# A change to a kernel

A Trainium2 kernel in Tile for eight cores. Each change is traced through the code before it is run; then its result is given, and at the end why.

## The inputs

From the reference program:

~~~python
D_MODEL = 1024
BATCH = 1
SEQ = 1024
DEPTH = 2
N_A = DEPTH // 2
N_B = DEPTH - N_A
HEAD_DIM = 64
N_HEADS = D_MODEL // HEAD_DIM
N_META = 16
BLOCK = 128
PAD = BLOCK - N_META
D_DECAY_LORA = max(32, int(round(1.8 * D_MODEL ** 0.5 / 32)) * 32)
D_AAA_LORA = max(32, int(round(1.8 * D_MODEL ** 0.5 / 32)) * 32)
D_MV_LORA = max(32, int(round(1.3 * D_MODEL ** 0.5 / 32)) * 32)
D_GATE_LORA = max(32, int(round(0.6 * D_MODEL ** 0.8 / 32)) * 32)
D_FF = int(math.ceil(8 * D_MODEL / 3 / 256)) * 256
CONV_WIDTH = 3
GN_EPS = 64e-5
RMS_EPS = 1e-6
kernel_name = "yoco_rwkv7_stickbreaking_hybrid"
~~~

The reference program's inputs, by name, type and shape, before any split over the cores:

~~~text
x: bfloat16 [1, 1024, 1024]
meta_tokens: bfloat16 [16, 1024]
norm_mix_g: bfloat16 [2, 1024]
norm_ffn_g: bfloat16 [2, 1024]
ffn_up: bfloat16 [2, 1024, 5632]
ffn_conv_w: bfloat16 [2, 3, 5632]
ffn_conv_b: bfloat16 [2, 5632]
ffn_down: bfloat16 [2, 2816, 1024]
rw_mix: bfloat16 [1, 6, 1024]
rw_wr: bfloat16 [1, 1024, 1024]
rw_wk: bfloat16 [1, 1024, 1024]
rw_wv: bfloat16 [1, 1024, 1024]
rw_wo: bfloat16 [1, 1024, 1024]
rw_w0: bfloat16 [1, 1024]
rw_w1: bfloat16 [1, 1024, 64]
rw_w2: bfloat16 [1, 64, 1024]
rw_a0: bfloat16 [1, 1024]
rw_a1: bfloat16 [1, 1024, 64]
rw_a2: bfloat16 [1, 64, 1024]
rw_g1: bfloat16 [1, 1024, 160]
rw_g2: bfloat16 [1, 160, 1024]
rw_kk: bfloat16 [1, 1024]
rw_ka: bfloat16 [1, 1024]
rw_rk: bfloat16 [1, 16, 64]
rw_lnx_g: bfloat16 [1, 1024]
rw_lnx_b: bfloat16 [1, 1024]
rw_v0: bfloat16 [0, 1024]
rw_v1: bfloat16 [0, 1024, 32]
rw_v2: bfloat16 [0, 32, 1024]
kv_norm_g: bfloat16 [1024]
sb_wk: bfloat16 [1024, 1024]
sb_wv: bfloat16 [1024, 1024]
sb_wq: bfloat16 [1, 1024, 1024]
sb_wo: bfloat16 [1, 1024, 1024]
final_norm_g: bfloat16 [1024]
~~~

## The kernel

This version passes the check below. Parts that the changes do not touch are left out, as marked.

~~~python
from contextlib import ExitStack
import numpy as np
import concourse.bass as bass
from concourse import mybir
from concourse.kernels.custom_comms.mesh import tile_mesh_alltoall_device
from concourse.libnrt import PhysicalAddress, get_dma_mask_from_physical, logical_to_physical_core_id
AF = mybir.ActivationFunctionType
OP = mybir.AluOpType
BF = mybir.dt.bfloat16
HF = mybir.dt.float16
F32 = mybir.dt.float32
G8 = [list(range(8))]
L, D, NM, T, NC_ = 1040, 1024, 16, 130, 8
E0 = T + 4
E1 = T + 2
FF, F2 = 2816, 5632
C = 64
NCH = 17
LP = NCH * C
NPAIR = 9
LN2 = float(np.log(2.0))
GN_EPS, RMS_EPS = 64e-5, 1e-6
def input_shard_spec():
    ax = ("core_a", "core_b", "hbm")
    return {
        "rw_kk": (None, ax),
        "rw_ka": (None, ax),
        "rw_rk": (None, ax, None),
        "rw_lnx_g": (None, ax),
        "rw_lnx_b": (None, ax),
    }
# ... lines 32 to 50 left out
def kernel(tc, ins, outs):
    nc = tc.nc
    V, A, P, PE = nc.vector, nc.scalar, nc.gpsimd, nc.tensor
# ... lines 54 to 56 left out
    def evac(out, in_):
        flip[0] ^= 1
        if flip[0]:
            A.copy(out, in_)
        else:
            V.tensor_copy(out, in_)
# ... lines 63 to 66 left out
    with cpool as cp, wpool as wp:
        def slab_rows(w2d, k0, n=4, gate=None, gate_fn=None):
            t = wp.tile([128, 4, 1024], BF, name="slab", tag="slab")
            if gate is not None:
                (gate_fn or P.tensor_copy)(t[0:1, 0, 0:1], gate)
            nc.sync.dma_start(out=t[:, 0:n, :], in_=w2d[k0 * 128:(k0 + n) * 128, :].rearrange("(k p) n -> p k n", p=128))
            return t
        def slab_cols(w2d, c0, gate=None):
            t = wp.tile([128, 8, 512], BF, name="slabc", tag="slab")
            if gate is not None:
                P.tensor_copy(t[0:1, 0, 0:1], gate)
            nc.sync.dma_start(out=t[:], in_=w2d[:, c0:c0 + 512].rearrange("(k p) n -> p k n", p=128))
            return t
        def two(w2d, gate=None, gate_fn=None):
            return [slab_rows(w2d, 0, gate=gate, gate_fn=gate_fn), slab_rows(w2d, 4)]
        def ksl(slabs, kt, m):
            return slabs[kt // 4][:, kt % 4, m * 128:(m + 1) * 128]
        cst = cp.tile([128, cnp.shape[1]], HF, name="cst")
        A.dma_start(out=cst[:, 0:128], in_=cdram[:, 0:128])
        A.preload_act_table_set("natural_log_exp_and_others")
        def cc(name):
            o, n = coff[name]
            return cst[:, o:o + n]
        ident = cc("ident")
        identb = cp.tile([128, 128], BF, name="identb")
        V.tensor_copy(identb[:], ident)
        ones = cp.tile([128, 128], BF, name="ones")
        V.memset(ones[:], 1.0)
        mb = cp.tile([128, E0], BF, name="mb")
        V.memset(mb[:], 1.0)
        V.memset(mb[:, 0:2], 0.0)
        epsr = cp.tile([128, 1], F32, name="epsr")
        V.memset(epsr[:], RMS_EPS)
        epsg = cp.tile([128, 1], F32, name="epsg")
        V.memset(epsg[:], GN_EPS)
        bkk = cp.tile([128, 1], F32, name="bkk")
        V.memset(bkk[:], 10.0 * LN2)
        H = cp.tile([128, 8, E0], F32, name="H")
        VT = cp.tile([128, 112], F32, name="VT")
        CV = [cp.tile([128, 4, 44], F32, name=f"CV{i}") for i in range(2)]
        YG = cp.tile([128, 4 + LP], HF, name="YG")
# ... lines 108 to 111 left out
        for nme in "kvrg":
            rcv[nme] = rp.tile([128, LP], HF, name=f"r_{nme}")
            P.memset(rcv[nme][:, L:LP], 0.0)
        rwa = rp.tile([128, 2, LP], HF, name="r_wa")
# ... lines 116 to 118 left out
        AR = p1.tile([128, 2, LP], BF, name="AR")
        ARc = AR[:].rearrange("p a (c s) -> p a c s", s=C)
        PP = p1.tile([128, NCH, C + 1], F32, name="PP")
        aF = p1.tile([128, NCH, C], HF, name="aF")
        bt = p1.tile([128, NCH, C], BF, name="bt")
        kt = p1.tile([128, NCH, C], BF, name="kt")
        bh = p1.tile([128, NCH, C], HF, name="bh")
        kh = p1.tile([128, NCH, C], HF, name="kh")
        bvb = p1.tile([128, LP], HF, name="bvb")
        SS = p1.tile([128, NCH + 1, C], HF, name="SS")
# ... lines 129 to 133 left out
        ET = mybir.EngineType
        with tc.sbuf_pool(name="p0", bufs=1) as sp, tc.psum_pool(name="q0", bufs=8) as pp, tc.manual_schedule(engines={ET.PE, ET.Activation, ET.DVE, ET.SP}):
            def bank(dt=F32):
                return pp.tile([128, 512 if dt is F32 else 1024], dt, name="bk", tag="bk")
            xa = sp.tile([128, 1024], BF, name="xa")
            xm = sp.tile([22, 1024], BF, name="xm")
            offx = nc.s_assert_within(pid * T - 20 * s1, 0, 890, skip_runtime_bounds_check_because="core 0 starts at 0, core 7 at 890")
            xin = ins["x"][0]
            vA = sp.tile([64, 128], BF, name="vA")
            vB = p1.tile([32, 128], BF, name="vB")
            vC = sp.tile([5, 128], BF, name="vC")
# ... lines 145 to 149 left out
            w1t = sp.tile([128, 8, 64], BF, name="w1t")
            a1t = sp.tile([128, 8, 64], BF, name="a1t")
            g1t = sp.tile([128, 8, 160], BF, name="g1t")
            w2t = sp.tile([65, 1024], BF, name="w2t")
            a2t = sp.tile([65, 1024], BF, name="a2t")
# ... lines 155 to 160 left out
            def vec(t, nm, r0, n):
                nc.sync.dma_start(out=t[r0:r0 + n, :], in_=ins[nm][:].flatten().rearrange("(r p) -> r p", p=128))
# ... lines 163 to 175 left out
            vt = sp.tile([128, 64], F32, name="vt")
            vtb = sp.tile([128, 64], BF, name="vtb")
# ... lines 178 to 180 left out
            sq = sp.tile([128, 1024], BF, name="sq")
            ss = sp.tile([128, 2], F32, name="ss")
            V.memset(ss[:], 1.0)
            A.activation(sq[:], xa[:], AF.Square, accum_out=ss[:, 0:1])
            nm_ = sp.tile([22, 1024], HF, name="nm_")
            V.scalar_tensor_tensor(nm_[:], xm[:], 1.0, xm[:], OP.mult, OP.mult, accum_out=ss[0:22, 1:2])
            rs = sp.tile([128, 2], F32, name="rs")
            A.activation(rs[:], ss[:], AF.Ln, scale=1.0 / D, bias=epsr[:])
            A.activation(rs[:], rs[:], AF.Exp, scale=-0.5)
            na = sp.tile([128, 1024], HF, name="na")
            V.tensor_scalar(na[:], xa[:], rs[:, 0:1], None, OP.mult)
            V.tensor_scalar(nm_[:], xm[:], rs[0:22, 1:2], None, OP.mult)
            def vb(i, n, k=8):
                return vtb[:, i:i + k].unsqueeze(2).to_broadcast([128, k, n])
            xpn = sp.tile([128, 8, 154], HF, name="xpn")
# ... lines 196 to 212 left out
            xpr = sp.tile([128, 8, 154], BF, name="xpr")
# ... lines 214 to 225 left out
            ng = sp.tile([128, 8, T], HF, name="ng")
            dx = sp.tile([128, 8, T], HF, name="dx")
            V.tensor_copy(ng[:], xpn[:, :, bass.ds(off + 4, T)])
            V.tensor_tensor(dx[:], xpn[:, :, bass.ds(off + 3, T)], ng[:], OP.subtract)
            def mix_tile():
                return sp.tile([128, 8, T], HF, name="mx", tag="mx", bufs=4)
            def mixed_v(i):
                m = mix_tile()
                for k in range(8):
                    V.scalar_tensor_tensor(m[:, k, :], dx[:, k, :], vt[:, 16 + 8 * i + k:17 + 8 * i + k], ng[:, k, :], OP.mult, OP.add)
                return m
            def mixed_a(i):
                m = mix_tile()
                for k in range(8):
                    A.activation(m[:, k, :], dx[:, k, :], AF.Copy, scale=vt[:, 16 + 8 * i + k:17 + 8 * i + k])
                V.tensor_tensor(m[:], m[:], ng[:], OP.add)
                return m
            def mixed_p(i):
                m = mix_tile()
                P.tensor_tensor(m[:], dx[:], vb(16 + 8 * i, T), OP.mult)
                P.tensor_tensor(m[:], m[:], ng[:], OP.add)
                return m
            sndt = [wp.tile([128, 4096], HF, name="slabh", tag="slab") for _ in range(2)]
# ... lines 249 to 253 left out
            def a2a(nme):
                tile_mesh_alltoall_device(tc, by8(rcv[nme]), snd[nme], replica_groups=G8)
# ... lines 256 to 264 left out
            tw = sp.tile([65, T], HF, name="tw")
            ta = sp.tile([65, T], HF, name="ta")
# ... lines 267 to 271 left out
            for ia, (nme, w2, tt, sc) in enumerate((("w", w2t, tw, -0.5 * float(np.exp(-0.5))), ("a", a2t, ta, -0.5))):
                tmp = sp.tile([128, 8, T], F32, name="tmp", bufs=2)
# ... lines 274 to 282 left out
            def proj(dst, slabs, src, g0=0, g1=3):
                for g in range(g0, g1):
                    m0, n = 3 * g, min(3, 8 - 3 * g)
                    b = bank()
                    for j in range(n):
                        for k in range(8):
                            PE.matmul(b[:, j * T:(j + 1) * T], ksl(slabs, k, m0 + j), src[:, k, :], start=(k == 0), stop=(k == 7))
                    A.copy(dst[:, m0:m0 + n, :], b[:, 0:n * T].rearrange("p (m t) -> p m t", m=n))
# ... lines 291 to 303 left out
            gs = wp.tile([128, 4096], BF, name="slabg", tag="slab")
            g2a, g2b = gs[:, 0:1024], gs[0:32, 1024:2048]
            cvr = gs[0:88, 2048:2560].rearrange("p (l a t) -> p l a t", l=2, a=2)
            tg1 = p1.tile([128, T], HF, name="tg1")
            tg2 = p1.tile([32, T], HF, name="tg2")
# ... lines 309 to 328 left out
            cum = wp.tile([128, 2048], F32, name="slabf", tag="slab")[:, 0:LP]
            Pinv = wp.tile([128, 2048], F32, name="slabf", tag="slab")[:, 0:LP].rearrange("p (c s) -> p c s", s=C)
            rn = wp.tile([128, 2048], F32, name="slabf", tag="slab")[:, 0:LP]
            hb = wp.tile([128, 4096], HF, name="slabh", tag="slab")
# ... lines 333 to 339 left out
            k2 = wp.tile([128, 4096], HF, name="slabh", tag="slab")[:, 0:LP].rearrange("p (c s) -> p c s", s=C)
            k2f = k2.rearrange("p c s -> p (c s)")
            kam = sp.tile([128, 2], F32, name="kam")
# ... lines 343 to 355 left out
            def keys1(lo, hi):
                V.scalar_tensor_tensor(kknf[:, lo:hi], rcv["k"][:, lo:hi], kkv, rn[:, lo:hi], OP.mult, OP.mult)
                hl = min(hi, L)
                V.tensor_tensor(nbf[:, lo:hl], kknf[:, lo:hl], rwa[:, 1, lo:hl], OP.mult)
            def keys2(lo, hi):
                c0, c1 = lo // C, hi // C
                V.tensor_tensor(aF[:, c0:c1], kkn[:, c0:c1], PP[:, c0:c1, 0:C], OP.mult)
                A.copy(ARc[:, 0, c0:c1], aF[:, c0:c1])
                V.tensor_tensor(bt[:, c0:c1], nb[:, c0:c1], Pinv[:, c0:c1], OP.mult)
                V.tensor_tensor(kt[:, c0:c1], k2[:, c0:c1], Pinv[:, c0:c1], OP.mult)
            def keys3(lo, hi):
                c0, c1 = lo // C, hi // C
                V.tensor_tensor(ARc[:, 1, c0:c1], rv["r"][:, c0:c1], PP[:, c0:c1, 1:C + 1], OP.mult)
            def keys4(lo, hi):
                c0, c1 = lo // C, hi // C
                V.tensor_tensor(bh[:, c0:c1], nb[:, c0:c1], Ph[:, c0:c1], OP.mult)
                V.tensor_tensor(kh[:, c0:c1], k2[:, c0:c1], Ph[:, c0:c1], OP.mult)
# ... lines 373 to 386 left out
            brk = p1.tile([128, 128], HF, name="brk")
            mones = p1.tile([128, 128], HF, name="mones")
            cen = p1.tile([128, 128], HF, name="cen")
            gl = p1.tile([128, LP], HF, name="gl")
            bog = p1.tile([128, LP], HF, name="bog")
# ... lines 392 to 394 left out
            def gate():
                for g in range(3):
                    m0, n = 3 * g, min(3, 8 - 3 * g)
                    b = b1()
                    for j in range(n):
                        PE.matmul(b[:, j * T:(j + 1) * T], g2a[:, (m0 + j) * 128:(m0 + j + 1) * 128], tg1[:], start=True, stop=False)
                        PE.matmul(b[:, j * T:(j + 1) * T], g2b[:, (m0 + j) * 128:(m0 + j + 1) * 128], tg2[:], start=False, stop=True)
                    A.copy(snd["g"][:, m0:m0 + n, :], b[:, 0:n * T].rearrange("p (m t) -> p m t", m=n))
                    yield
                a2a("g")
                wo0.extend(two(ins["rw_wo"][0], rcv["g"][0:1, 0:1]))
                yield
# ... lines 407 to 429 left out
        with ExitStack():
# ... lines 431 to 433 left out
            with tc.sbuf_pool(name="p1b", bufs=5) as st, tc.psum_pool(name="q1b", bufs=8) as pp:
                def b1(dt=F32):
                    return pp.tile([128, 512 if dt is F32 else 1024], dt, name="b1", tag="b1")
                load = {"A": 0.0, "V": 0.0}
                def ev(out, in_, cols):
                    ca, cv = load["A"] + cols * 0.83 + 60, load["V"] + cols * 1.04 + 65
                    if ca <= cv:
                        load["A"] = ca
                        A.copy(out, in_)
                    else:
                        load["V"] = cv
                        V.tensor_copy(out, in_)
                def mm(out, l, r, start=False):
                    PE.matmul(out, l, r, start=start, stop=True, skip_group_check=True)
                hsl = [slice(64 * h, 64 * h + 64) for h in range(2)]
                def scan_chunk(c, QG):
                    j = c % 2
                    b = b1()
                    for h in range(2):
                        mm(b[hsl[h], 0:64], ident[hsl[h], hsl[h]], QG[hsl[h], j, 2, :], True)
                    for h in range(2):
                        mm(b[hsl[h], 0:64], QG[hsl[h], j, 0, :], SS[hsl[h], c, :])
                    V.scalar_tensor_tensor(SS[:, c + 1, :], SS[:, c, :], PP[:, c, C:C + 1], b[:, 0:64], OP.mult, OP.add)
                    load["V"] += 200
                fin = ((0, 512), (512, 384), (896, 192))
                def bonus(g):
                    o, n = fin[g]
                    bb = b1()
                    PE.matmul(bb[:, 0:n], brk[:], bvb[:, o:o + n], start=True, stop=True)
                    bo = st.tile([128, 512], HF, name="bo", bufs=1)
                    V.tensor_tensor(bo[:, 0:n], bb[:, 0:n], rcv["v"][:, o:o + n], OP.mult)
                    V.scalar_tensor_tensor(bog[:, o:o + n], bo[:, 0:n], lbv, rcv["g"][:, o:o + n], OP.add, OP.mult)
                    load["V"] += 2 * n
                    yield
                def finish(g, y):
# ... lines 469 to 471 left out
                    y2 = st.tile([128, 512], BF, name="y2", bufs=2)
                    A.activation(y2[:, 0:n], yc[:, 0:n], AF.Square)
                    yg = st.tile([128, 512], HF, name="yg", bufs=2)
# ... lines 475 to 478 left out
                    rs2 = st.tile([128, 512], F32, name="rs2", bufs=2)
                    A.activation(rs2[:, 0:n], va[:, 0:n], AF.Ln, bias=epsg[:])
                    rs3 = st.tile([128, 512], HF, name="rs3", bufs=2)
# ... lines 482 to 486 left out
                def pair(p):
# ... lines 488 to 491 left out
                    MK = st.tile([128, 2, 5, 64], HF, name="MK", bufs=9)
# ... lines 493 to 506 left out
                    def np_tile():
                        b = b1()
                        return b[:, 0:384].rearrange("p (h a t) -> p h a t", h=2, a=3), st.tile([128, 2, 3, 64], HF, name="NP", bufs=14)
# ... lines 510 to 520 left out
                    for it in range(1, 5):
# ... lines 522 to 533 left out
                        if it == 3:
                            TM = st.tile([128, 2, 4, 64], HF, name="TM", bufs=6)
# ... lines 536 to 545 left out
                    TX = st.tile([128, 2, 2, 64], HF, name="TX", bufs=6)
                    UW = st.tile([128, 2, 128], HF, name="UW", bufs=6)
                    QG = st.tile([128, 2, 4, 64], HF, name="QG", bufs=8)
# ... lines 549 to 565 left out
                    for i in range(6):
                        if nch == 1 and i in (0, 2, 3):
                            continue
                        for d in range(2):
                            for c in range(nch):
                                hs, rs_ = hsl[c ^ d], hsl[c]
                                U, W = UW[rs_, d, 0:64], UW[rs_, d, 64:128]
                                TMi = lambda a: TM[rs_, d, a, :]
                                l, r, o = ((W, TMi(2), 0), (W, MK[rs_, d, 1, :], 1), (TMi(2), U, 2), (TMi(3), TMi(0), 2), (U, MK[rs_, d, 1, :], 3), (TMi(0), MK[rs_, d, 3, :], 3))[i]
                                mm(bc[c][hs, 64 * o:64 * o + 64], l, r, i == 0 or (nch == 1 and i == 1))
                    for c in range(nch):
                        if nch == 2:
                            ev(QG[:, c].rearrange("p a t -> p (a t)"), bc[c][:, 0:256], 256)
                        else:
                            for o in (1, 3):
                                ev(QG[:, c, o, :], bc[c][:, 64 * o:64 * o + 64], 64)
                    yield
                    ready[p] = post(p, n, nch, QG)
                    qgs[p] = QG
                def scan():
                    for c in range(NCH - 1):
                        while c // 2 not in qgs:
                            yield
                        scan_chunk(c, qgs[c // 2])
                        scanned[0] = c + 1
                        yield
                def post(p, n, nch, QG):
                    yield
                    g = 0 if p < 4 else 1 if p < 7 else 2
                    if ys[g] is None:
                        ys[g] = st.tile([128, 512], HF, name="ysb", bufs=3)
                    b = b1()
                    o = (p - (0, 4, 7)[g]) * 128
                    for j in range(nch):
                        tt = slice(128 * p + 64 * j, 128 * p + 64 * j + 64)
                        for h in range(2):
                            mm(b[hsl[h], 64 * j:64 * j + 64], SS[hsl[h], 2 * p + j, :], QG[hsl[h], j, 1, :], j == 0)
                        for h in range(2):
                            mm(b[hsl[h], 64 * j:64 * j + 64], SS[hsl[h], 2 * p + j, :], AR[hsl[h], 1, tt])
                    V.tensor_tensor(ys[g][:, o:o + n].rearrange("p (a t) -> p a t", t=64), b[:, 0:n].rearrange("p (a t) -> p a t", t=64), QG[:, 0:nch, 3, :], OP.add)
                    load["V"] += 200
                    if p in (3, 6, 8):
                        yield
                        yield from finish(g, ys[g])
                ready, qgs, scanned = {}, {}, [0]
                order = list(range(NPAIR))
                scn = scan()
                live, tick, done, tail = [], 0, 0, []
                while live or order or done < NPAIR or tail:
                    if order:
                        live.append(pair(order.pop(0)))
                    if tick == 0:
                        live.append(prep())
                        live.append(gate())
                    if tick in (11, 13, 15):
                        live.append(bonus((tick - 11) // 2))
                    tick += 1
                    gens = list(live)
                    half = (len(gens) + 1) // 2
                    for part in (gens[:half], gens[half:]):
                        next(scn, None)
                        for gen in part:
                            if next(gen, "end") == "end":
                                live.remove(gen)
                    if done in ready and scanned[0] >= min(2 * done + 2, NCH - 1):
                        tail.append(ready.pop(done))
                        done += 1
                    for gen in list(tail):
                        if next(gen, "end") == "end":
                            tail.remove(gen)
        p1stack.close()
        rstack.close()
        def a2a_tokens(sp, bank, src_ap, ne, name):
            wb = bank()
            for _ in range(9):
                PE.matmul(wb[:, 0:3 * ne], ones[:], src_ap[:, 0:3, :], start=True, stop=True)
            r = sp.tile([128, 8, ne], HF, name="rcv" + name)
            tile_mesh_alltoall_device(tc, r[:], src_ap, replica_groups=G8)
            return r
        def windows(buf, start, ne):
            a = buf[:, start:start + ne].unsqueeze(1).to_broadcast([128, 8, ne])
            return bass.AP(a.tensor, a.offset, [a.ap[0], [T, 8], [1, ne]])
        def add_proj(sp, bank, slabs, src, hv, ne):
            for g in range(3):
                m0, n = 3 * g, min(3, 8 - 3 * g)
                b = bank()
                for j in range(n):
                    for k in range(8):
                        PE.matmul(b[:, j * ne:(j + 1) * ne], ksl(slabs, k, m0 + j), src[:, k, :], start=(k == 0), stop=(k == 7))
                V.tensor_tensor(hv[:, m0:m0 + n, :], hv[:, m0:m0 + n, :], b[:, 0:n * ne].rearrange("p (m t) -> p m t", m=n), OP.add)
        def rstd(sp, bank, hv, ne, warm=0, keep=None, inv=None):
            b = bank()
            sq = sp.tile([128, 8, E0], BF, name="sqn")
            for k0, k1 in ((0, 3), (3, 6), (6, 8)):
                A.activation(sq[:, k0:k1, 0:ne], hv[:, k0:k1, :], AF.Square)
                for k in range(k0, k1):
                    PE.matmul(b[:, 0:ne], ones[:], sq[:, k, 0:ne], start=(k == 0), stop=(k == 7))
            wb = bank() if warm else None
            for _ in range(warm):
                PE.matmul(wb[:, 0:3 * ne], ones[:], sq[:, 0:3, 0:ne], start=True, stop=True)
            r = keep if keep is not None else sp.tile([128, E0], F32, name="rstd")
            lg = inv if inv is not None else r
            A.activation(lg[:, 0:ne], b[:, 0:ne], AF.Ln, scale=1.0 / D, bias=epsr[:])
            A.activation(r[:, 0:ne], lg[:, 0:ne], AF.Exp, scale=-0.5)
            if inv is not None:
                A.activation(inv[:, 0:ne], lg[:, 0:ne], AF.Exp, scale=0.5)
            return r
        def prescaled(sp, hv, gi, ne, name):
            t = sp.tile([128, 8, ne], F32, name=name)
            for k in range(8):
                V.tensor_scalar(t[:, k, :], hv[:, k, :], VT[:, gi + k:gi + k + 1], None, OP.mult)
            return t
        def normed(out, hg, r, ne):
            for k in (0, 2, 4, 6):
                V.tensor_tensor(out[:, k:k + 2, :], hg[:, k:k + 2, :], r[:, 0:ne].unsqueeze(1).to_broadcast([128, 2, ne]), OP.mult)
        fw = {}
        def ffn_loads(lay, n0=0, n1=17, gate=None):
            up, dn = ins["ffn_up"][lay], ins["ffn_down"][lay]
            cb, dsl = fw.setdefault(lay, ({}, {}))
            for n, i in list(enumerate((0, 5, 6, "d0", 1, 7, "d1", 2, 8, "d2", 3, 9, "d3", 4, 10, "d4", "d5")))[n0:n1]:
                gt = gate if n < 10 else None
                if isinstance(i, int):
                    cb[i] = slab_cols(up, 512 * i, gt)
                else:
                    j = int(i[1])
                    dsl[j] = slab_rows(dn, 4 * j, min(4, 22 - 4 * j), gate=gt)
        def ffn(lay, hv, ne, mask, extra=None, idle=None):
            no = ne - 2
            if lay == 0:
                ffn_loads(0)
            cb, dsl = fw[lay]
            if extra is not None:
                extra()
            with tc.sbuf_pool(name="ff", bufs=1) as sp, tc.psum_pool(name="fq", bufs=5) as pp, tc.manual_schedule(engines={mybir.EngineType.Activation, mybir.EngineType.Pool}):
                def bank():
                    return pp.tile([128, 512], F32, name="bk", tag="bk")
                hg = prescaled(sp, hv, 16 + 8 * lay, ne, "hg")
                hb = sp.tile([128, 8, ne], BF, name="hb")
                for k0, k1 in ((0, 3), (3, 6), (6, 8)):
                    P.tensor_copy(hb[:, k0:k1, :], hg[:, k0:k1, :])
                pre = {}
                early = (0, 22, 1, 23)
                for m in early:
                    pre[m] = bank()
                r = rstd(sp, bank, hv, ne, 0, *((rlast, rinv) if lay == 0 else ()))
                for k in range(8):
                    for m in early:
                        PE.matmul(pre[m][:, 0:ne], cb[m // 4][:, k, (m % 4) * 128:(m % 4) * 128 + 128], hb[:, k, :], start=(k == 0), stop=(k == 7))
                A.preload_act_table_set("silu_and_others")
                if mask is not None:
                    V.tensor_tensor(r[:, 0:ne], r[:, 0:ne], mask, OP.mult)
                hn = sp.tile([128, 8, ne], HF, name="hn")
                normed(hn, hg, r, ne)
                act = sp.tile([128, 22, no], HF, name="act")
                acc = [pp.tile([128, 512], F32, name=f"acc{i}", bufs=1) for i in range(3)]
                w = CV[lay]
                def conv(m):
                    if m in pre:
                        b = sp.tile([128, ne], F32, name=f"u{m}")
                        V.tensor_tensor(b[:], pre[m][:, 0:ne], r[:, 0:ne], OP.mult)
                    else:
                        b = bank()
                    for k in range(0 if m not in pre else 8, 8):
                        PE.matmul(b[:, 0:ne], cb[m // 4][:, k, (m % 4) * 128:(m % 4) * 128 + 128], hn[:, k, :], start=(k == 0), stop=(k == 7))
                    t = sp.tile([128, no], F32, name="cv", bufs=8)
                    A.activation(t[:], b[:, 2:ne], AF.Identity, scale=w[:, 2, m:m + 1], bias=w[:, 3, m:m + 1])
                    V.scalar_tensor_tensor(t[:], b[:, 1:ne - 1], w[:, 1, m:m + 1], t[:], OP.mult, OP.add)
                    V.scalar_tensor_tensor(t[:], b[:, 0:no], w[:, 0, m:m + 1], t[:], OP.mult, OP.add)
                    return t
                def gated(i, tg, tv):
                    sg = sp.tile([128, no], F32, name="sg", bufs=4)
                    A.activation(sg[:], tg[:], AF.Silu)
                    V.tensor_tensor(act[:, i, :], sg[:], tv[:], OP.mult)
                def down(i):
                    for m in range(8):
                        PE.matmul(acc[m // 3][:, (m % 3) * no:(m % 3) * no + no], dsl[i // 4][:, i % 4, m * 128:(m + 1) * 128], act[:, i, :], start=(i == 0 and m % 3 == 0), stop=(i == 21), skip_group_check=True)
                hist = []
                for i in range(22):
                    if i == 4 and idle is not None:
                        idle()
                    tg = conv(i)
                    tv = conv(22 + i)
                    hist.append((i, tg, tv))
                    if i >= 1:
                        gated(*hist[i - 1])
                    if i >= 3:
                        down(i - 3)
                gated(*hist[21])
                A.preload_act_table_set("natural_log_exp_and_others")
                for i in range(19, 22):
                    down(i)
                ho = hv[:, :, 2:ne]
                for g in range(3):
                    n = min(3, 8 - 3 * g)
                    V.tensor_tensor(ho[:, 3 * g:3 * g + n, :], ho[:, 3 * g:3 * g + n, :], acc[g][:, 0:n * no].rearrange("p (m t) -> p m t", m=n), OP.add)
            return ho
        with tc.sbuf_pool(name="w0", bufs=1) as sp, tc.psum_pool(name="w0q", bufs=4) as pp:
            bank = lambda: pp.tile([128, 512], F32, name="bk", tag="bk")
            yr = a2a_tokens(sp, bank, windows(YG, 0, E0), E0, "y")
            add_proj(sp, bank, wo0, yr, H, E0)
        rstack = ExitStack()
        rp = rstack.enter_context(tc.sbuf_pool(name="rcv1", bufs=1))
        rkq = rp.tile([128, 2, L], HF, name="r1_kq")
        rcv = {"v": rp.tile([128, L], HF, name="r1_v"), "k": rkq[:, 0, :], "q": rkq[:, 1, :]}
        OG = rp.tile([128, 2 + L], HF, name="OG")
        V.memset(OG[:, 0:2], 0.0)
        rlast = rp.tile([128, E0], F32, name="rlast")
        rinv = rp.tile([128, E0], F32, name="rinv")
        skq = rp.tile([128, 2, 8, T], HF, name="skq")
        s1v = rp.tile([128, 8, T], HF, name="s1v")
        wstack = ExitStack()
        wp2 = wstack.enter_context(tc.sbuf_pool(name="wpool2", bufs=1))
        wsb = {}
        def load_qkv():
            for n, w in (("k", ins["sb_wk"]), ("q", ins["sb_wq"][0]), ("v", ins["sb_wv"])):
                wsb[n] = []
                for i in range(2):
                    t = wp2.tile([128, 4, 1024], BF, name=f"w2_{n}{i}")
                    P.tensor_copy(t[0:1, 0, 0:1], H[0:1, 7, 0:1])
                    nc.sync.dma_start(out=t[:], in_=w[i * 512:(i + 1) * 512, :].rearrange("(k p) n -> p k n", p=128))
                    wsb[n].append(t)
        h2 = ffn(0, H, E0, None, load_qkv)
        wo1 = two(ins["sb_wo"][0])
        with tc.sbuf_pool(name="qk", bufs=1) as sp, tc.psum_pool(name="qkp", bufs=7) as pp, tc.manual_schedule(engines={mybir.EngineType.Activation}):
            bank = lambda: pp.tile([128, 512], F32, name="bk", tag="bk")
            ho = h2[:, :, 2:E1]
            xkv = sp.tile([128, 8, T], HF, name="xkv")
            xq = sp.tile([128, 8, T], HF, name="xq")
            for x, gi in ((xkv, 32), (xq, 8)):
                for k in range(8):
                    V.scalar_tensor_tensor(x[:, k, :], ho[:, k, :], VT[:, gi + k:gi + k + 1], rlast[:, 4:4 + T], OP.mult, OP.mult)
            r = rstd(sp, bank, ho, T)
            A.preload_act_table_set("softplus")
            rr = sp.tile([128, T], F32, name="rr")
            V.tensor_tensor(rr[:], r[:, 0:T], rinv[:, 4:4 + T], OP.mult)
            for nme, src in (("k", xkv), ("q", xq), ("v", xkv)):
                dst = s1v if nme == "v" else skq[:, "kq".index(nme)]
                gs = [(3 * g, min(3, 8 - 3 * g)) for g in range(3)]
                bs = [bank() for _ in gs]
                todo = [(k, g) for k in range(8) for g in range(3)] if nme == "k" else [(k, g) for g in range(3) for k in range(8)]
                for k, g in todo:
                    m0, n = gs[g]
                    for j in range(n):
                        PE.matmul(bs[g][:, j * T:(j + 1) * T], ksl(wsb[nme], k, m0 + j), src[:, k, :], start=(k == 0 and j == 0), stop=(k == 7), skip_group_check=True)
                for (m0, n), b in zip(gs, bs):
                    bv = b[:, 0:n * T].rearrange("p (m t) -> p m t", m=n)
                    V.scalar_tensor_tensor(dst[:, m0:m0 + n, :], bv, 0.125 if nme == "q" else 1.0, rr[:].unsqueeze(1).to_broadcast([128, n, T]), OP.mult, OP.mult)
                if nme == "q":
                    tile_mesh_alltoall_device(tc, rkq[:].rearrange("p a (r t) -> p a r t", r=8), skq[:], "R P a S F -> S P a R F", replica_groups=G8)
                elif nme == "v":
                    tile_mesh_alltoall_device(tc, rcv["v"][:].rearrange("p (r t) -> p r t", r=8), dst[:], replica_groups=G8)
        wstack.close()
        ffn_loads(1, 0, 3, rcv["v"][0:1, 0:1])
        groups = [(0, 384), (384, 384), (768, 256)]
        hsl = [slice(64 * h, 64 * h + 64) for h in range(2)]
        nkb = 9
        tail0 = 1024
        tn = L - tail0
        lead = {g: (q0 + qn - 1) // 128 for g, (q0, qn) in enumerate(groups)}
        def mm(out, l, r, start=False):
            PE.matmul(out, l, r, start=start, stop=True, skip_group_check=True)
        with tc.sbuf_pool(name="at", bufs=1) as sp, tc.manual_schedule(engines={mybir.EngineType.Activation, mybir.EngineType.PE, mybir.EngineType.DVE, mybir.EngineType.Pool}):
            vtok = sp.tile([128, 9, 128], HF, name="vtok")
            units = {}
            zer = sp.tile([128, 512], HF, name="zer")
            V.memset(zer[:], 0.0)
            with tc.psum_pool(name="atp", bufs=3) as pp:
                ssum = sp.tile([128, 2, nkb - 1, tn], HF, name="ssum")
                tails = {}
                Dv, es, ex = {}, {}, {}
                def prefix(g, kb):
                    q0, qn = groups[g]
                    qs, n, ls, sb_ = units[g, kb]
                    first = kb == lead[g]
                    for h in range(2):
                        mm(Dv[g][:, h, qs - q0:qn], cc("nst"), sb_[:, h, :], first and (h == 0 or g < 2))
                def exponent(g, kb):
                    q0, qn = groups[g]
                    qs, n, ls, sb_ = units[g, kb]
                    es[g, kb] = e = sp.tile([128, 2, 384], F32, name="e", bufs=6)
                    V.tensor_tensor(e[:, :, 0:n], Dv[g][:, :, qs - q0:qn], ls, OP.subtract)
                def advance(g, kb):
                    q0, qn = groups[g]
                    qs, n, ls, sb_ = units[g, kb]
                    if kb > 0:
                        for h in range(2):
                            mm(Dv[g][:, h, qs - q0:qn], cc("nstc"), sb_[:, h, :])
                        prefix(g, kb - 1)
                def weights(g, kb):
                    n = units[g, kb][1]
                    ex[g, kb] = wt = sp.tile([128, 2, 384], HF, name="wt", bufs=4)
                    A.activation(wt[:, :, 0:n], es.pop((g, kb))[:, :, 0:n], AF.Exp)
                def unit(i, parts):
                    z = pp.tile([128, 2, 512], F32, name="z2")
                    off, cols = 0, []
                    for part in parts:
                        if part == "tail":
                            for h in range(2):
                                mm(z[:, h, off + 8 * tn:off + nkb * tn], zer[:, 0:128], zer[:, 0:tn], True)
                            for kb in range(nkb):
                                kn = min(128, L - 128 * kb)
                                for h in range(2):
                                    mm(z[0:kn, h, off + kb * tn:off + (kb + 1) * tn], rcv["k"][hsl[h], 128 * kb:128 * kb + kn], rcv["q"][hsl[h], tail0:L], kb == 0)
                            for h in range(2):
                                mm(z[0:tn, h, off + 8 * tn:off + nkb * tn], ident[0:tn, 0:tn], cc("nbg")[0:tn, 0:tn])
                            n = nkb * tn
                        else:
                            g, kb = part
                            q0, qn = groups[g]
                            qs = max(q0, 128 * kb)
                            n = q0 + qn - qs
                            for h in range(2):
                                mm(z[:, h, off:off + n], rcv["k"][hsl[h], 128 * kb:128 * kb + 128], rcv["q"][hsl[h], qs:qs + n], True)
                            if 128 * kb >= q0:
                                for h in range(2):
                                    mm(z[:, h, off:off + 128], ident, cc("nbg"))
                        cols.append((part, off, n))
                        off += n
                    ls = sp.tile([128, 2, off], HF, name=f"ls{i}")
                    sb_ = sp.tile([128, 2, off], HF, name=f"sb{i}")
                    s32 = sp.tile([128, 2, 512], F32, name="s32", bufs=4)
                    A.activation(s32[:, :, 0:off], z[:, :, 0:off], AF.Softplus)
                    V.tensor_tensor(ls[:], s32[:, :, 0:off], z[:, :, 0:off], OP.subtract)
                    P.tensor_copy(sb_[:], s32[:, :, 0:off])
                    for part, o, n in cols:
                        if part == "tail":
                            tails["ls"], tails["sb"] = ls[:, :, o:o + n], sb_[:, :, o:o + n].rearrange("p h (k t) -> p h k t", t=tn)
                        else:
                            g, kb = part
                            units[part] = (max(groups[g][0], 128 * kb), n, ls[:, :, o:o + n], sb_[:, :, o:o + n])
                def vt(b, g):
                    ks = range(8 * g, min(9, 8 * g + 8))
                    for k in ks:
                        n = min(128, L - 128 * k)
                        PE.transpose(b[0:n, (k % 8) * 128:(k % 8) * 128 + 128], rcv["v"][:, 128 * k:128 * k + n], ident)
                    n = 128 if g == 0 else 16
                    A.copy(vtok[0:n, ks[0]:ks[-1] + 1, :], b[0:n, 0:128 * len(ks)].rearrange("p (k c) -> p k c", c=128))
                order = [[(2, 6), (2, 5)], [(1, 3)], [(2, 7), (1, 5), "tail"], [(2, 4), (2, 3)], [(1, 4), (2, 2)], [(1, 2)], [(0, 2), (0, 1)], [(1, 1)], [(2, 1), (2, 0)], [(1, 0)], [(0, 0)]]
                ld = 3
                for i, parts in enumerate(order):
                    unit(i, parts)
                    if i == 0:
                        vb_ = [pp.tile([128, 1024], HF, name=f"vb{g}", bufs=1) for g in range(2)]
                        idle = vb_[1]
                    if i == 3:
                        vt(vb_[0], 0)
                        vt(vb_[1], 1)
                        wm = pp.tile([128, 512], F32, name="vb1", bufs=1)
                        Dv[2] = pp.tile([128, 2, 256], F32, name="vb0", bufs=1)
                    if i == 4:
                        prefix(2, 7)
                    if i in (7, 9):
                        advance(2, 7 if i == 7 else 6)
                    if i in (5, 7, 9):
                        exponent(2, 7 - (i - 5) // 2)
                    if i > 4:
                        for _ in range(1 if i < 10 else 5):
                            mm(wm[:], zer[:, 0:128], zer[:], True)
                    for _ in range(2):
                        if i > 0 and ld < 8:
                            ffn_loads(1, ld, ld + 1, rcv["v"][0:1, 0:1])
                            ld += 1
                sv, lst = tails["sb"], tails["ls"]
                P.memset(ssum[:, :, nkb - 2, :], 0.0)
                P.tensor_copy(ssum[0:tn, :, nkb - 2, :], sv[0:tn, :, nkb - 1, :])
                for kb in range(nkb - 3, -1, -1):
                    P.tensor_tensor(ssum[:, :, kb, :], ssum[:, :, kb + 1, :], sv[:, :, kb + 1, :], OP.add)
                A.preload_act_table_set("natural_log_exp_and_others")
                Dv[1] = pp.tile([128, 2, 512], F32, name="z2")
                Dv[0] = pp.tile([128, 2, 512], F32, name="z2")
                O2 = pp.tile([128, 2, 512], F32, name="z2")
                OO = [O2[:, 0, :], O2[:, 1, :]]
                DT = pp.tile([128, 512], F32, name="vb1", bufs=1)
                begun = set()
                def output(g, kb):
                    q0, qn = groups[g]
                    qs, n, ls, sb_ = units[g, kb]
                    c0 = qs - q0
                    wt = ex.pop((g, kb))
                    if g < 2:
                        for h in range(2):
                            mm(OO[g][hsl[h], c0:qn], vtok[:, kb, hsl[h]], wt[:, h, 0:n], (g, h) not in begun)
                            begun.add((g, h))
                    else:
                        for i in range(c0 // 128, 2):
                            for h in range(2):
                                mm(OO[i][hsl[h], 384:512], vtok[:, kb, hsl[h]], wt[:, h, 128 * i - c0:128 * i - c0 + 128], (i, h) not in begun)
                                begun.add((i, h))
                def tail1():
                    dv = DT[:, 0:2 * nkb * tn].rearrange("p (h k t) -> p h k t", h=2, t=tn)
                    mm(dv[:, :, 0:nkb - 1, :], cc("nst"), sv[:, :, 0:nkb - 1, :], True)
                    mm(dv[:, :, nkb - 1, :], cc("nst")[0:tn, :], sv[0:tn, :, nkb - 1, :])
                    mm(dv[:, :, 0:nkb - 1, :], cc("neg"), ssum[:])
                def tail15():
                    et = sp.tile([128, 2, nkb * tn], F32, name="et")
                    V.tensor_tensor(et[:], DT[:, 0:2 * nkb * tn].rearrange("p (h k) -> p h k", h=2), lst, OP.subtract)
                    wtt = sp.tile([128, 2, nkb, tn], HF, name="wtt")
                    A.activation(wtt[:], et[:].rearrange("p h (k t) -> p h k t", t=tn), AF.Exp)
                    return wtt
                def tail2(wtt):
                    o = DT[:, 320:320 + 2 * tn].rearrange("p (h t) -> p h t", h=2)
                    for kb in range(nkb):
                        kn = min(128, L - 128 * kb)
                        mm(o, vtok[0:kn, kb, :], wtt[0:kn, :, kb, :])
                    for h in range(2):
                        A.copy(OG[hsl[h], 2 + tail0:2 + L], o[hsl[h], h, :])
                early = [(2, 7), (2, 6), (2, 5)]
                seq = [(1, 5), (2, 4), (1, 4), (2, 3), (1, 3), (2, 2), (0, 2), (1, 2), (2, 1), (0, 1), (1, 1), "t", (2, 0), (1, 0), (0, 0)]
                advance(2, 5)
                prefix(1, lead[1])
                for st in early:
                    weights(*st)
                late = list(early)
                for st in seq:
                    if st == (1, 3):
                        prefix(0, lead[0])
                    if st == (1, 2):
                        tail1()
                    if st == "t":
                        wtt = tail15()
                    else:
                        exponent(*st)
                        advance(*st)
                        weights(*st)
                        late.append(st)
                    for _ in range(2 if len(late) > 2 else 1):
                        if len(late) > 1:
                            output(*late.pop(0))
                for st in late:
                    output(*st)
                tail2(wtt)
                q1, n1 = groups[1]
                V.tensor_copy(OG[:, 2 + q1:2 + q1 + n1], OO[1][:, 0:n1])
                A.copy(OG[:, 2:2 + n1], OO[0][:, 0:n1])
                q2 = groups[2][0]
                for i in range(2):
                    (V.tensor_copy if i else A.copy)(OG[:, 2 + q2 + 128 * i:130 + q2 + 128 * i], OO[i][:, 384:512])
        with tc.sbuf_pool(name="w1", bufs=1) as sp, tc.psum_pool(name="w1q", bufs=4) as pp:
            bank = lambda: pp.tile([128, 512], F32, name="bk", tag="bk")
            orr = a2a_tokens(sp, bank, windows(OG, 0, E1), E1, "o")
            ffn_loads(1, 8, 17, orr[0:1, 0, 0:1])
            add_proj(sp, bank, wo1, orr, h2, E1)
        rstack.close()
        mb1 = cp.tile([128, E1], BF, name="mb1")
        V.tensor_copy(mb1[:], mb[:, bass.ds(2 * s1, E1)])
        gpc = tc.sbuf_pool(name="gather", bufs=1)
        gp = gpc.__enter__()
        ga = [gp.tile([65, 8, 2, 256], BF, name=f"ga{i}") for i in range(4)]
        h4 = ffn(1, h2, E1, mb1[:], idle=lambda: [P.memset(t[:], 0.0) for t in ga])
        with tc.sbuf_pool(name="fin", bufs=1) as sp, tc.psum_pool(name="finq", bufs=6) as pp:
            bank = lambda dt=F32: pp.tile([128, 512 if dt is F32 else 1024], dt, name="bk", tag="bk")
            gh = sp.tile([128, 8, T], BF, name="gh")
            for k in range(8):
                V.tensor_scalar(gh[:, k, :], h4[:, k, :], VT[:, 40 + k:41 + k], None, OP.mult)
            bt = [bank(BF) for _ in range(4)]
            sq = sp.tile([128, 8, T], BF, name="sqf")
            rb = bank()
            for k0, k1 in ((0, 3), (3, 6), (6, 8)):
                A.activation(sq[:, k0:k1, :], h4[:, k0:k1, :], AF.Square)
                for k in range(k0, k1):
                    for t in range(2):
                        PE.matmul(rb[0:65, t:t + 1], sq[:, k, 65 * t:65 * t + 65], ones[:, 0:1], start=(k == 0 and t == 0), stop=(k == 7), skip_group_check=True)
            for k in range(8):
                for t in range(2):
                    PE.transpose(bt[k // 2][0:65, t * 256 + (k % 2) * 128:t * 256 + (k % 2) * 128 + 128], gh[:, k, 65 * t:65 * t + 65], identb[:])
            rt = sp.tile([65, 2], F32, name="rt")
            A.activation(rt[:], rb[0:65, 0:2], AF.Ln, scale=1.0 / D, bias=epsr[0:65])
            A.activation(rt[:], rt[:], AF.Exp, scale=-0.5)
            om = [sp.tile([65, 2, 256], BF, name=f"om{i}") for i in range(4)]
            for i in range(4):
                bv = bt[i][0:65, 0:512].rearrange("p (a f) -> p a f", a=2)
                if i % 2:
                    for a in range(2):
                        A.activation(om[i][:, a, :], bv[:, a, :], AF.Identity, scale=rt[:, a:a + 1])
                else:
                    V.tensor_tensor(om[i][:], bv, rt[:].unsqueeze(2).to_broadcast([65, 2, 256]), OP.mult)
            with tc.collective(replica_groups=G8, shared_outs=[t[:] for t in ga], sems=4) as col:
                for arm in tc.SwitchCoreId([mybir.EngineType.Pool]):
                    me = arm.logical % 8
                    phys = [logical_to_physical_core_id(arm.logical - me + i, arm.node_id_4) for i in range(8)]
                    if me:
                        dst = PhysicalAddress.from_phys(phys[0], node_id=arm.node_id_4)
                        for i in range(4):
                            col.remote_dma(ga[i][:, me], om[i][:], remote_sem=col.sems[i], pid=dst.pnc, routing_id=dst.rid, dma_engine_mask=get_dma_mask_from_physical(phys[me], phys[0]))
                    else:
                        col.wait_entry_barrier(synchronizes=[t[:] for t in ga])
                        for i in range(4):
                            col.wait_inc(col.sems[i], sum(bin(get_dma_mask_from_physical(q, phys[0])).count("1") for q in phys[1:]), acquire=[ga[i][:]])
            out = outs[0][0]
            for i in range(4):
                fs = slice(256 * i, 256 * i + 256)
                q = nc.sync if i % 2 else A
                q.dma_start(out=out[0:49, fs], in_=om[i][16:65, 0, :])
                q.dma_start(out=out[49:114, fs], in_=om[i][:, 1, :])
            for i in range(4):
                fs = slice(256 * i, 256 * i + 256)
                for q, r0, r1 in ((A, 1, 4), (nc.sync, 4, 8)):
                    q.dma_start(out=out[130 * r0 - 16:130 * r1 - 16, fs].rearrange("(a p) f -> p a f", p=65), in_=ga[i][:, r0:r1].rearrange("p r a f -> p (r a) f"))
        gpc.__exit__(None, None, None)
~~~

## The check

Each version is built for the chip and then run in the instruction-level simulator with its race detector on. The run must end, and the outputs must be finite and agree with the reference within bounds. A version can fail by a data race, a semaphore race, a deadlock, NaN or inf, wrong values, a read of memory that it has not written, or a refusal by the build. The simulator fills memory that was never written with NaN and refuses most reads of bytes that still belong to an earlier tile. Tile gives a tile its slot at its first write; tiles of one tag take their slots in the order in which the code first writes them, while other ready work may be reordered; a deadlock over slots is found when the kernel is built.

## Change 1, to the kernel above

~~~diff
--- before.py
+++ after.py
@@ -763,6 +763,8 @@
             bank = lambda: pp.tile([128, 512], F32, name="bk", tag="bk")
             yr = a2a_tokens(sp, bank, windows(YG, 0, E0), E0, "y")
             add_proj(sp, bank, wo0, yr, H, E0)
+        _d=nc.dram_tensor('dbg_H1',[128, 8, 134],F32,kind='Internal')
+        nc.gpsimd.dma_start(out=_d[:],in_=H[:])
         rstack = ExitStack()
         rp = rstack.enter_context(tc.sbuf_pool(name="rcv1", bufs=1))
         rkq = rp.tile([128, 2, L], HF, name="r1_kq")
@@ -786,6 +788,8 @@
                     wsb[n].append(t)
         h2 = ffn(0, H, E0, None, load_qkv)
         wo1 = two(ins["sb_wo"][0])
+        _d=nc.dram_tensor('dbg_H2',[128, 8, 132],F32,kind='Internal')
+        nc.gpsimd.dma_start(out=_d[:],in_=h2)
         with tc.sbuf_pool(name="qk", bufs=1) as sp, tc.psum_pool(name="qkp", bufs=7) as pp, tc.manual_schedule(engines={mybir.EngineType.Activation}):
             bank = lambda: pp.tile([128, 512], F32, name="bk", tag="bk")
             ho = h2[:, :, 2:E1]
@@ -970,7 +974,7 @@
                     for h in range(2):
                         A.copy(OG[hsl[h], 2 + tail0:2 + L], o[hsl[h], h, :])
                 early = [(2, 7), (2, 6), (2, 5)]
-                seq = [(1, 5), (2, 4), (1, 4), (2, 3), (1, 3), (2, 2), (0, 2), (1, 2), (2, 1), (0, 1), (1, 1), "t", (2, 0), (1, 0), (0, 0)]
+                seq = [(1, 5), (2, 4), (1, 4), (0, 2), (1, 3), (2, 3), (0, 1), (1, 2), (2, 2), (0, 0), (1, 1), (2, 1), (1, 0), "t", (2, 0)]
                 advance(2, 5)
                 prefix(1, lead[1])
                 for st in early:
@@ -1000,12 +1004,16 @@
                 q2 = groups[2][0]
                 for i in range(2):
                     (V.tensor_copy if i else A.copy)(OG[:, 2 + q2 + 128 * i:130 + q2 + 128 * i], OO[i][:, 384:512])
+        _d=nc.dram_tensor('dbg_OG',[128, 1040],BF,kind='Internal')
+        nc.gpsimd.dma_start(out=_d[:],in_=OG[:,2:2+L])
         with tc.sbuf_pool(name="w1", bufs=1) as sp, tc.psum_pool(name="w1q", bufs=4) as pp:
             bank = lambda: pp.tile([128, 512], F32, name="bk", tag="bk")
             orr = a2a_tokens(sp, bank, windows(OG, 0, E1), E1, "o")
             ffn_loads(1, 8, 17, orr[0:1, 0, 0:1])
             add_proj(sp, bank, wo1, orr, h2, E1)
         rstack.close()
+        _d=nc.dram_tensor('dbg_H3',[128, 8, 132],F32,kind='Internal')
+        nc.gpsimd.dma_start(out=_d[:],in_=h2)
         mb1 = cp.tile([128, E1], BF, name="mb1")
         V.tensor_copy(mb1[:], mb[:, bass.ds(2 * s1, E1)])
         gpc = tc.sbuf_pool(name="gather", bufs=1)
~~~

### Trace

1. Hunks in order.
 - After `w0`: DRAM tensor `dbg_H1`, [128,8,134] F32, and a gpsimd DMA from `H[:]`.
 - After `ffn(0, ...)`: `dbg_H2`, [128,8,132] F32, and a gpsimd DMA from `h2`.
 - In `at`: `seq` is permuted; this touches `Dv[0]`, `Dv[1]`, `Dv[2]`, `es`, `ex`, `late`, and tags `z2`, `e`, `wt`.
 - After `at`: `dbg_OG`, [128,1040] BF, and a gpsimd DMA from `OG[:,2:2+L]`.
 - After `rstack.close()`: `dbg_H3`, [128,8,132] F32, from `h2`.

2. `dbg_H1`: `H` is `[128, 8, E0]` F32 with E0 = 134, so shapes and dtypes match. `add_proj` has written groups 0-2, so all 8 planes are touched before the read. Could `ffn`'s later write to `H` overtake the DMA? Tile records the DMA as a reader of `H` and makes the later in-place add wait for it.

3. `dbg_H2` and `dbg_H3`: `ffn` returns `hv[:, :, 2:ne]`, which has 132 columns. Each destination is [128,8,132] F32, so there is no cast. These closed views are ordinary strided sources.

4. `dbg_OG`: `OG` is HF and the destination is BF, so this DMA casts. The Trainium skill allows a cast during DMA only from GpSimd, and `nc.gpsimd` issues it. Every column 2..1041 is written: 0-383 from `OO[0]`, 384-767 from `OO[1]`, 768-1023 from the two copies, and 1024-1039 by `tail2`. The operand is legal.

5. `seq` as a set. Old and new both hold (1,5)..(1,0), (2,4)..(2,0), (0,2)..(0,0) and "t": 15 entries each. Within a group kb still descends: group 0 as 2,1,0; group 1 as 5,4,3,2,1,0; group 2 as 4,3,2,1,0. `tail1` fires at (1,2), index 7; "t" is now index 13, still later. `tail2(wtt)` follows the loop. The tail order holds.

6. Who starts each `Dv`? `Dv[2]` is started in the unit loop by `prefix(2, 7)`. `Dv[1]` is started by `prefix(1, lead[1])`, lead[1] = 767//128 = 5, before the loop. `Dv[0]` is started only by
 `if st == (1, 3): prefix(0, lead[0])`
with lead[0] = 383//128 = 2. In the old order (1,3) is index 4 and (0,2) index 6, so the start comes first. In the new order (0,2) is index 3 and (1,3) index 4.

7. Trips by hand.
 - Index 0, (1,5): `exponent` reads `Dv[1]` started by prefix(1,5); advance runs; `late` becomes four, and outputs (2,7) and (2,6) write `O2`.
 - Index 1, (2,4), and index 2, (1,4): both accumulators are live.
 - Index 3, (0,2): qs = 256, n = 128. `V.tensor_tensor(e[:, :, 0:n], Dv[g][:, :, qs - q0:qn], ls, OP.subtract)` reads `Dv[0][:, :, 256:384]`.
 Does any earlier line write `Dv[0]`? Its tile is made by `pp.tile(..., name="z2")`, and until now only `prefix`/`advance` with g = 0 could write it. None has run. There is no memset of it either, so the read finds a tile with no first write.

8. Could the manual schedule put prefix(0,2) ahead of that read? DVE and PE are both named in `tc.manual_schedule`, and the prefix is traced after the read, so it is a later writer. The dependency runs the wrong way: that matmul must wait for the read. Reordering does not rescue it.

9. Could stale slot contents serve instead? `Dv[0]` takes one of the three `z2` slots, which held the units' `z` tiles. Those bytes belong to an earlier tile. The read is refused whether it is caught by the build at the tile without a slot or by the simulator.

10. If the read went through: `advance(0, 2)` issues `nstc` and then prefix(0,1) with start False. At index 4 prefix(0,2) with start True overwrites columns 256:384 and clears the has_written bits of each of the two banks, by the Trainium skill. Its result lacks the `nstc` sum and the (0,1) prefix in those columns, so the numbers would be wrong as well. This is later than the read.

11. Slots elsewhere: `e` has 6 and three early entries are popped by `weights` first, so at most one is outstanding afterwards. `wt` has 4: three early plus (1,5) make four, then two outputs drain; the following steps hold three at most. `z2` has three slots for `Dv[1]`, `O2` and `Dv[0]`. None of these is exceeded.

12. Ranking: the four debug DMAs read written tiles with legal operands. The certain fault, on every schedule, is the read of `Dv[0]` by exponent(0,2) before prefix(0,2), met ahead of the wrong sums of step 10. The forecast is a refusal of a read of never-written or foreign memory; a builder error at the slotless tile is a lesser possibility.

Verdict before the run: it reads memory that it has not written, or goes out of bounds (chance of passing: 3 in 100).

### Result

The version read memory that it had not written, or went out of bounds.

~~~text
concourse.bass_interp.WorkerFailure: Worker process crashed during simulation: 1 (exit code 1), 2 (exit code 1), 3 (exit code 1), 4 (exit code 1), 5 (exit code 1), 6 (exit code 1), 7 (exit code 1), 8 (exit code 1)
Worker 1 raised RuntimeError: Attempt to read data for psum tensor z2_3927 (id: 263) accessed memory that's potentially conflicting with
- z2_3900 (line 863, id: 261)
(The other workers' errors are in this exception's `raised`, and on stderr.)
~~~

## Trying a fix

Steps 6 to 9 found this: z2_3927 is Dv[0], read unwritten at (0, 2). Line 863, counted from the hunk header, is `z = pp.tile(...)` in `unit`, hence z2_3900. A repair must start Dv[0] before that read; tying `prefix` to (0, 2) does so and keeps the new order.

~~~diff
--- before.py
+++ after.py
@@ -982,5 +982,5 @@
                 late = list(early)
                 for st in seq:
-                    if st == (1, 3):
+                    if st == (0, 2):
                         prefix(0, lead[0])
                     if st == (1, 2):
~~~

The start matmuls of Dv[0] now precede its first read, and `advance(0, 2)` adds to them instead of being overwritten. Dv[1] and O2 are first written at (1, 5) or before, so Dv[0] takes the third z2 slot after the last units' readers, which are already issued. `wt` peaks at four of four. The remaining risk lies in what the crash hid: the dbg_OG cast DMA and dbg_H3; both read written tiles and look legal. Chance of passing: 92 in 100.

The patched version passed the check.

The run confirms that starting `Dv[0]` before its read cures the fault with the new `seq` and all four debug DMAs kept; no run tested those DMAs alone, and the patched version was not run on a chip. What it gives up is distance: the old list put the start two trips before the read, the patch puts it in the same trip. Another place, not tried here, is beside `prefix(1, lead[1])`, before the loop.

## Why change 1 failed

The deciding rule stands in the check: most reads of bytes that still belong to an earlier tile are refused, and this `V.tensor_tensor` read of `Dv[0]` is one of them. Before the change, the order of `seq` alone protected these lines, since the entry that triggers the start stood two places ahead of the first read of `Dv[0]`.

A chip would be harmed (not run): the exponent would subtract from stale scores, and its weights feed the output.

The trace in hindsight. The forecast was right. Steps 6 and 7 decided it, and both hold: the first finds the only start of `Dv[0]`, the second places the read ahead of it. Recounted: 15 entries in both lists, `lead[0]` = 2, `lead[1]` = 5, n = 128 for (0, 2), "t" at index 13.

Step 9 left open whether the build or the simulator would refuse the read; the result settles it: the build went through and the simulator refused. Step 10's second fault was not reached in the run, and the patched version does not have it, since its prefix precedes `advance(0, 2)`.

To carry over. When a list that drives a loop is permuted, look for lines keyed to one of its entries, such as `if st == (1, 3)`, and check that each accumulator's starting matmul still precedes its first read.
